# A change to a kernel

A Trainium2 kernel in raw Bass. Each change is traced through the code before it is run; then its result is given, and at the end why.

## The inputs

From the reference program:

~~~python
D_MODEL = 1024
BATCH = 1
SEQ = 256
DEPTH = 1
CTX_LEN = 256
GRID_W = 64
A_HEADS = 4
A_DK = 128
A_DV = 128
A_KW = A_HEADS * A_DK
A_VW = A_HEADS * A_DV
A_CHUNK = 64
B_WIDTH = 512
HYENA_ORDER = 2
HYENA_SHORT = 3
HYENA_EMB = 33
HYENA_BANDS = (HYENA_EMB - 1) // 2
HYENA_FFN = 64
HYENA_FAST_DECAY = 0.3
HYENA_SLOW_DECAY = 1.5
HYENA_TARGET = 1e-2
HYENA_SHIFT = 0.05
HYENA_L1_EPS = 1e-6
D_FF = 2816
N_MOD = 9
RMS_EPS = 1e-6
COL_V = 0
COL_FFW = COL_V + A_VW
COL_FBW = COL_FFW + A_KW
COL_Q = COL_FBW + A_KW
COL_G = COL_Q + A_KW
COL_HY = COL_G + A_VW
COL_MERGE = COL_HY + 3 * B_WIDTH
IN_COLS = COL_MERGE + 2 * D_MODEL
DEPTH_2 = 2
Q_BLOCK = 128
RET_CHUNK = 128
NORM_EPS = 1e-6
DIFF_HEADS = 4
DIFF_HEAD_DIM = 64
DIFF_V_DIM = 2 * DIFF_HEAD_DIM
DIFF_WIDTH = DIFF_HEADS * DIFF_V_DIM
PARTIAL_ROT_DIM = DIFF_HEAD_DIM // 4
PARTIAL_ROPE_THETA = 500000.0
RET_HEADS = 4
RET_KEY_DIM = 128
RET_VAL_DIM = 128
RET_WIDTH = RET_HEADS * RET_VAL_DIM
RET_ROPE_THETA = 10000.0
def setup_inputs(seed=0):
    out = dict(first_inputs(seed))
    for name, value in second_inputs(seed + 1).items():
        if name != "x":
            out[name + "_2"] = value
    return out
def setup_inputs(seed=0):
    import zlib
    import numpy as np
    out = dict(_drawn_inputs(seed))
    spreads = {}
    factors = {'ctx': 7.348,
     'c_ctx': 5.254,
     'hgrn_lb_logits': 8.0,
     'hyena_conv_b': 5.967,
     'hyena_freq1': 4.463,
     'hyena_freq2': 6.006,
     'diff_q_norm_2': 8.0,
     'diff_k_norm_2': 8.0,
     'diff_lam_q2_2': 8.0,
     'diff_subln_2': 5.293,
     'ret_group_norm_2': 7.334,
     'gqa_q_norm_2': 8.0,
     'gqa_k_norm_2': 8.0}
    for name, (base, spread) in spreads.items():
        noise = np.random.default_rng([zlib.crc32(name.encode()), seed]).standard_normal(out[name].shape)
        drawn = base * np.exp(spread * noise) if base else spread * noise
        out[name] = __import__('jax').numpy.asarray(drawn.astype(out[name].dtype))
    for name, factor in factors.items():
        out[name] = (out[name] * factor).astype(out[name].dtype)
    return out
~~~

## The kernel

This version passes the check below. Parts that the changes do not touch are left out, as marked.

~~~python
import math
from contextlib import ExitStack
import numpy as np
import concourse.bass as bass
from concourse import mybir
F32 = mybir.dt.float32
F32R = mybir.dt.float32r
U8 = mybir.dt.uint8
ALU = mybir.AluOpType
ACT = mybir.ActivationFunctionType
AX = mybir.AxisListType.X
ds = bass.ds
P = 128
T = 256
TT = T // P
D = 1024
KD = D // P
# ... lines 18 to 20 left out
LAYERS = 2
PANEL = 2048
COLS = PANEL // KD
ROWK = PANEL // D
SLOTS = 4
UNROLL = 4
# ... lines 27 to 34 left out
N_MOD, N_WIN = 9 * D // COLS, 6144 // COLS
N_UP, N_DOWN, N_BR, N_OUT = DFF // P, DFF // (P * ROWK), 512 // (P * ROWK), D // (P * ROWK)
G_MOD = 0
G_UP1 = G_MOD + N_MOD
# ... lines 39 to 45 left out
G_LAYER = G_DOWN2 + N_DOWN
N_PROJ, N_MIN, N_MOUT = 30, MLP // COLS, MLP // (P * ROWK)
# ... lines 48 to 50 left out
O_MOUT = O_MIN + N_MIN
PER_LAYER = O_MOUT + N_MOUT
PANELS = G_LAYER + LAYERS * PER_LAYER
# ... lines 54 to 64 left out
assert PER_LAYER % UNROLL == 0 and R_PER_LAYER % 2 == 0
# ... lines 66 to 76 left out
MATS, NMATS = columns(("ident", P), ("block64", P), ("after", P), ("before", P), ("rot_part", P), ("rot_axial", P),
                      ("rot_ret", P), ("fold", 2))
# ... lines 79 to 81 left out
def shape_constants():
    f4 = np.float32
# ... lines 84 to 90 stand in the diff
    def rotation(m, base, half):
        for i in range(half):
            m[base + half + i, base + i] = -1
            m[base + i, base + half + i] = 1
    for b in (0, 64):
        rotation(mats["rot_part"], b, 8)
        rotation(mats["rot_axial"], b, 16)
        rotation(mats["rot_axial"], b + 32, 16)
    rotation(mats["rot_ret"], 0, 64)
# ... lines 100 to 169 left out
    return {
        "mats": np.concatenate([mats[k] for k in MATS], 1),
# ... lines 172 to 178 left out
def build(nc, stream, xT, ctxT, vec1, vec2, lbrow, hyw, mats, tabs, masks, posemb, hyc, window, zT, spectra, out):
    with ExitStack() as ctx:
        def sb(name, shape, dt=F32):
            return ctx.enter_context(nc.sbuf_tensor(name, shape, dt))
        def sem(name):
            return ctx.enter_context(nc.semaphore(name))
        landing = sb("landing", [P, SLOTS, PANEL])
        whi, wlo = (sb(n, [P, 2, PANEL], F32R) for n in ("whi", "wlo"))
        xhi, xlo = (sb(n, [P, KD, 2 * T], F32R) for n in ("xhi", "xlo"))
        ahi, alo = (x[:, 0:2 * ROWK].rearrange("p (r k) t -> p r k t", k=ROWK) for x in (xhi, xlo))
        h = sb("h", [P, KD, T])
        big = sb("big", [P, 50, T])
# ... lines 191 to 197 stand in the diff
        mcol = sb("mcol", [P, 72, 2])
        scol = sb("scol", [P, 64])
        gains = sb("gains", [P, 8, KD])
        eps = sb("eps", [P, 2])
        rstd = sb("rstd", [P, 2, T])
        token_rstd = sb("token_rstd", [P, 2 * TT])
        ws = sb("ws", [P, 10880])
        ps = ctx.enter_context(nc.psum_tensor("ps", [P, 8, 512], F32))
# ... lines 206 to 219 left out
        def m1(name, i=0, n=1):
            a = VEC1[name][0] + i
            return v1[:, a:a + n]
        def m2(l, name, i=0, n=1):
            a = VEC2[name][0] + i
            return v2all[:, l, a:a + n]
        def mt(name):
            a = MATS[name][0]
            return mat[:, a:a + P]
# ... lines 229 to 233 left out
        mrow = W(4096, UNROLL, COLS)
# ... lines 235 to 272 left out
        VD = W(NTABS, TT, 512)
        VR = W(NTABS + 1024, TT, 512)
        VG = W(NTABS + 2048, TT, P)
# ... lines 276 to 300 left out
        smx = sb("smx", [P, 4, 8])
# ... lines 302 to 319 left out
        def lsem(name, n=0):
            s = sem(name)
            per[name] = n
# ... lines 323 to 335 stand in the diff
        dft_in = sem("dft_in")
        idft_in = sem("idft_in")
# ... lines 338 to 343 left out
        const_set = sem("const_set")
# ... lines 345 to 351 stand in the diff
        sums_out = lsem("sums_out", 9)
# ... lines 353 to 380 left out
        lam_mul, lam_mm, lam_exp, lam_set = (lsem("lam_" + n, 1) for n in ("mul", "mm", "exp", "set"))
        rp_sq, rp_sum, rp_rs = (lsem("rp_" + n, 4) for n in ("sq", "sum", "rs"))
        rp_n, rp_rot, rp_done = lsem("rp_n", 4), lsem("rp_rot", 6), lsem("rp_done", 6)
        sc_mm, sc_max, sc_exp, sc_w, sc_turn, sc_wT = (lsem("sc_" + n, 16) for n in ("mm", "max", "exp", "w", "turn", "wT"))
        pv_mm, pv_out = lsem("pv_mm", 8), lsem("pv_out", 8)
        rt_arg, rt_dec, rt_mm, rt_mul, rt_pv, rt_out = (lsem("rt_" + n, 4) for n in ("arg", "dec", "mm", "mul", "pv", "out"))
# ... lines 387 to 397 left out
        def panel_loop(eng, first, count, body):
            phase = first[1] if isinstance(first, tuple) else first
            g0 = first[0] if isinstance(first, tuple) else first
            if count >= 2 * UNROLL:
                with eng.Fori(0, count // UNROLL) as i:
# ... lines 403 to 409 left out
        def layer_panel(l, off):
            return (l * PER_LAYER + (G_LAYER + off), G_LAYER + off)
        block = ctx.enter_context(nc.Block())
        @block.sync
        def _(sp):
            sp.dma_start(v1[:], vec1).then_inc(vec_in, 16)
# ... lines 416 to 424 stand in the diff
                load(g, g % SLOTS)
            for b, (k, _) in enumerate(XHALVES):
                sp.wait_ge(layer_done, b + 1)
                sp.dma_start(out[:, k * T:(k + 2) * T], h[:, k:k + 2].rearrange("p k t -> p (k t)")).then_inc(out_done, 16)
            sp.wait_ge(out_done, 64)
        @block.gpsimd
        def _(pool):
# ... lines 432 to 447 stand in the diff
                    pool.wait_ge(xc_done, m + 1)
# ... lines 449 to 457 left out
                if n < len(LEVELS):
# ... lines 459 to 462 left out
                    pool.tensor_tensor(em.rearrange("p n (b s) -> p n b s", s=2 * hh), x, mid, ALU.subtract
                                    ).then_inc(lv_diff, 1)
                else:
                    x = XC[d][:].rearrange("p (g u) s -> p g u s", u=TT)
                    tot = x[:, :, 0, P:P + 1].to_broadcast([P, HEADS, P])
                    pool.tensor_tensor(em.rearrange("p (g u) s -> p g u s", u=TT)[:, :, 0], tot, x[:, :, 0, o:o + P],
# ... lines 469 to 475 stand in the diff
                high(g, g % SLOTS, g // SLOTS)
            diff(0)
            for j, g in enumerate(range(begin, end)):
                high(g, g % SLOTS, g // SLOTS)
# ... lines 480 to 482 left out
            whole = -(-end // UNROLL)
            for g in range(end, whole * UNROLL):
                high(g, g % SLOTS, g // SLOTS)
            with pool.Fori(whole, PANELS // UNROLL) as i:
                for j in range(UNROLL):
                    high(i * UNROLL + j, j, i)
            for g in range(PANELS - PANELS % UNROLL, PANELS):
                high(g, g % SLOTS, g // SLOTS)
        @block.vector
        def _(dve):
# ... lines 493 to 499 left out
            def lstep(ins):
# ... lines 501 to 511 stand in the diff
            def low_stage(first, n, last=True):
                panel_loop(dve, first, n if last else n - 1, lambda i, g, s: low(g + 1, (s + 1) % SLOTS))
            def part_low(src, r, r_phase, t):
                dve.wait_ge(act_hi, r + 1)
                v.tensor_tensor(alo[:, r_phase % 2, :, 0:t], src, ahi[:, r_phase % 2, :, 0:t].bitcast(F32),
                                ALU.subtract).then_inc(act_lo, 1)
            def row_stage(first, n, src, r0, r_phase, t, last=True, begun=False):
                if not begun:
                    part_low(src(0), r0, r_phase, t)
                g0, phase = first if isinstance(first, tuple) else (first, first)
                def body(i, g, s):
                    low(g + 1, (s + 1) % SLOTS)
                    part_low(src(i + 1), r0 + (i + 1), r_phase + (s - phase) % UNROLL + 1, t)
                panel_loop(dve, first, n - 1, body)
                if last:
                    low(g0 + n, (phase + n) % SLOTS)
                return g0 + n
            def norm_step(k, n, src, gain, shift, dst0):
# ... lines 530 to 535 left out
                if k >= 1:
# ... lines 537 to 540 left out
                    v.scalar_tensor_tensor(lo, tmp[:, j], shift(j), hi, ALU.add, ALU.subtract).then_inc(norm_lo, 1)
# ... lines 542 to 544 left out
            def residual(out0, end, add):
                for b in range(4):
                    if b < 3:
                        dve.wait_ge(sums_out, out0 + (b + 1))
                    else:
                        dve.wait_ge(panel_used, end)
                    add(b)
            def boundary(j, out0, end, add):
                gain = boundary_gain(j)
                def lows(b):
                    for k in XHALVES[b]:
                        dve.wait_ge(norm_hi, (5 + j) * KD + 2 * b + XHALVES[b].index(k) + 1)
                        v.scalar_tensor_tensor(xlo[:, k, 0:T], h[:, k], gain(k), xhi[:, k, 0:T].bitcast(F32), ALU.mult,
                                               ALU.subtract).then_inc(norm_lo, 1)
# ... lines 559 to 564 left out
            def fold(j, n=1):
# ... lines 566 to 571 left out
                last.then_inc(folded, 1)
            v.memset(ones[:], 1.0).then_inc(const_set, 1)
# ... lines 574 to 584 stand in the diff
                return lambda k: mcol[:, 8 * n + k, who:who + 1]
            def mod(n, who):
                return mcol[:, 8 * n:8 * n + 8, who]
            def sine_argument(n):
# ... lines 589 to 591 left out
                step(v.tensor_scalar(x, ps[0:64, 5, 0:T], m1(b)[0:64], m1(f)[0:64], ALU.add, ALU.mult))
                step(v.tensor_scalar(k, x, 1 / (2 * math.pi), ROUND, ALU.mult, ALU.add))
                step(v.tensor_scalar(k, k, ROUND, None, ALU.subtract))
# ... lines 595 to 611 left out
            def filter_step(q):
                if q in (F_MLP + 1, F_MLP + 3):
                    sine_argument((q - F_MLP) // 2)
                for o in range(2):
# ... lines 616 to 619 left out
                        inverse_norm(o)
                    if t in (6, 8, 10, 12):
# ... lines 622 to 635 stand in the diff
            for b in range(4):
                for k in (2 * b, 2 * b + 1):
# ... lines 638 to 654 left out
            dve.wait_ge(mod_added, 1 + N_MOD // UNROLL)
# ... lines 656 to 660 left out
            def up_stage(g0, which, t, last=True):
                def body(i, g, s):
                    low(g + 1, (s + 1) % SLOTS)
                    if isinstance(i, int) and i == N_UP - 1:
                        r0 = (R_DOWN1, R_DOWN2)[which]
                        part_low(hid_src(t)(0), r0, r0, t)
                    dve.wait_ge(silu_done, which * KFF + i + 1)
                    hid = hid_chunk(i, t)
# ... lines 669 to 674 stand in the diff
            def down1(b):
                for k in (2 * b, 2 * b + 1):
# ... lines 677 to 684 left out
            def win(i):
                low(G_WIN + i + 1, (G_WIN + i + 1) % SLOTS)
# ... lines 687 to 691 left out
            v.tensor_tensor(scol[:, 16:24], m1("logit0", 0, 8), m1("logit1", 0, 8), ALU.subtract).then_inc(lb_diff, 1)
            v.tensor_tensor(lrow[:, 0], lrow[:, 0], lrow[:, 1], ALU.subtract).then_inc(lb_diff, 1)
            dve.wait_ge(lb_sig, 2)
            v.tensor_scalar(scol[:, 24:32], scol[:, 16:24], -1.0, 1.0, ALU.mult, ALU.add).then_inc(lb_set, 1)
# ... lines 696 to 796 left out
            for o in range(2):
# ... lines 798 to 810 left out
                if o == 1:
                    part_low(chunk_src(Q0)(0), R_PA, R_PA, T)
                    low(G_PA + 1, (G_PA + 1) % SLOTS)
                    part_low(chunk_src(Q0)(1), R_PA + 1, R_PA + 1, T)
                dve.wait_ge(y_mm, o + 1)
                for c in range(4):
                    z, g = big[:, ZC[0] + c], big[:, ZC[1 + o] + c]
                    step(v.scalar_tensor_tensor(z, z, m1("hy_bias", 4 * o + c), ps[:, 6 + c // 2, (c % 2) * T:(c % 2 + 1) * T],
# ... lines 819 to 826 left out
            low(G_PB, G_PB % SLOTS)
            part_low(chunk_src(ZC[0])(0), R_PB, R_PB, T)
            dve.wait_ge(panel_used, G_PA + N_BR)
# ... lines 830 to 843 left out
            def scaled_add(col, b0):
# ... lines 845 to 847 left out
                                                      ALU.mult, ALU.add)
                    last.then_inc(h_set, 1)
                return add
            residual(6, G_OUT1 + N_OUT, scaled_add(mcolumn(5, 0), 0))
            norm(4, h, gcol(4), mcolumn(6, 0), 0)
            dve.wait_ge(small_in, 32)
            v.tensor_tensor(gains[:, 0], m1("final", 0, KD), m2(0, "attn_norm", 0, KD), ALU.mult).then_inc(final_set, 1)
            up_stage(G_UP2, 1, T)
            dve.wait_ge(hid_done, 2 * KFF)
            row_stage(G_DOWN2, N_DOWN, hid_src(T), R_DOWN2, R_DOWN2, T, begun=True)
# ... lines 858 to 864 left out
            for l in range(LAYERS):
                link[0], link[1] = l, 0
                def low_next(i):
                    low(l * PER_LAYER + (G_LAYER + i + 1), (G_LAYER + i + 1) % SLOTS)
# ... lines 869 to 884 left out
                def evict(i):
                    dve.wait_ge(panel_used, l * PER_LAYER + (G_LAYER + i + 1))
# ... lines 887 to 898 left out
                def lam_parts():
                    v.tensor_tensor(scol[:, 32:34], m2(l, "lam_q", 0, 2), m2(l, "lam_k", 0, 2), ALU.mult).then_inc(lam_mul, 1)
                    v.tensor_tensor(scol[:, 34:35], m2(l, "subln"), m2(l, "one_less"), ALU.mult)
                def lam_whole():
# ... lines 903 to 905 left out
                    v.tensor_tensor(scol[:, 36:37], scol[:, 36:37], m2(l, "lam_init"), ALU.subtract).then_inc(lam_set, 1)
# ... lines 907 to 1012 left out
                dve.wait_ge(panel_used, branch_end(0))
# ... lines 1014 to 1022 left out
                dve.wait_ge(panel_used, branch_end(1))
# ... lines 1024 to 1047 left out
                def relu(i, j):
                    dve.wait_ge(panel_used, first[0] + 1 + i)
# ... lines 1050 to 1080 left out
        def _(act):
# ... lines 1082 to 1103 left out
            def boundary(j):
                gain = boundary_gain(j)
                def high(b):
                    act.wait_ge(res_done, 4 * j + b + 1)
                    for k in XHALVES[b]:
                        a.activation(xhi[:, k, 0:T], h[:, k], ACT.Identity, scale=gain(k)).then_inc(norm_hi, 1)
# ... lines 1110 to 1137 left out
            def norm_high(k, n, shift, dst0):
                tmp = bigf[:, 4096:4096 + KD * T].rearrange("p (k t) -> p k t", t=T)
                act.wait_ge(norm_scaled, n * KD + k + 1)
                a.activation(xhi[:, k, dst0:dst0 + T], tmp[:, k], ACT.Identity, bias=shift(k)).then_inc(norm_hi, 1)
# ... lines 1142 to 1146 left out
            def first_high(src, r_phase, t, free):
                act.wait_ge(x_free, free)
                a.activation(ahi[:, r_phase % 2, :, 0:t], src(0), ACT.Identity).then_inc(act_hi, 1)
            def up_stage(g0, which, t):
                def body(i, g, s):
                    if isinstance(i, int) and i == N_UP - 1:
                        act.wait_ge(hid_done, which * KFF + ROWK)
                        first_high(hid_src(t), (R_DOWN1, R_DOWN2)[which], t, which + 1)
                    act.wait_ge(panel_used, g + 1)
                    a.activation(hid_chunk(i, t), ps[:, 2 * ((s - g0) % UNROLL), 0:t], ACT.Silu).then_inc(silu_done, 1)
                panel_loop(act, g0, N_UP, body)
            def row_stage(first, n, src, r_phase, t, ready=None, begun=False):
                g0, phase = first if isinstance(first, tuple) else (first, first)
                skip = 1 if begun else 0
                def body(i, g, s):
                    if ready is not None:
                        ready(i + skip)
                    act.wait_ge(panel_used, g - 1)
                    j = (r_phase + (s - phase) % UNROLL) % 2
                    a.activation(ahi[:, j, :, 0:t], src(i + skip), ACT.Identity).then_inc(act_hi, 1)
                rest = (g0 + skip, phase + skip) if isinstance(first, tuple) else first + skip
# ... lines 1168 to 1170 left out
            act.dma_start(mat[:], mats).then_inc(small_in, 16)
            act.dma_start(hyin[0:64], hyw).then_inc(hy_in, 16)
            act.dma_start(zfeat, zT).then_inc(hy_in, 16)
            act.dma_start(hwindow.rearrange("p u c -> p (u c)"), window).then_inc(hy_in, 16)
            act.dma_start(ws[:, FILT:FILT + 2048], hyc[:, 0:2048]).then_inc(hy_in, 16)
# ... lines 1176 to 1188 stand in the diff
            def filter_step(q):
                if q in (F_MLP + 1, F_MLP + 3):
# ... lines 1191 to 1193 left out
                for o in range(2):
                    t = q - F_ORDER - o * F_STEPS
                    if t == 2:
                        act.wait_ge(win_mul, 2 * (o + 1))
# ... lines 1198 to 1218 stand in the diff
            act.wait_ge(const_set, 3)
            for b in range(4):
# ... lines 1221 to 1234 left out
            act.wait_ge(mod_turned, N_MOD)
# ... lines 1236 to 1239 left out
            up_stage(G_UP1, 0, 2 * T)
# ... lines 1241 to 1250 left out
            def win(i):
                act.wait_ge(panel_used, G_WIN + i + 1)
                two = ps[:, i % 4 if i < N_FIRST else 4 + i % 2].rearrange("p (u n) -> p u n", n=COLS)
                ctx_two = ps[:, 4 + i % 2].rearrange("p (u n) -> p u n", n=COLS)
                if i < 2:
                    a.activation(Vx[:, :, i * COLS:(i + 1) * COLS], two, ACT.Identity)
                    last = a.activation(Vc[:, :, i * COLS:(i + 1) * COLS], ctx_two, ACT.Identity)
# ... lines 1258 to 1268 left out
            a.activation(scol[:, 16:24], scol[:, 16:24], ACT.Sigmoid).then_inc(lb_sig, 1)
            a.activation(lrow[:, 0], lrow[:, 0], ACT.Sigmoid).then_inc(lb_sig, 1)
            log_exp()
            for d in range(2):
# ... lines 1273 to 1281 left out
                a.activation(s0[d], ps[:, 2 + d].rearrange("p (g e) -> p g e", e=P), ACT.Identity).then_inc(cst_out, 1)
# ... lines 1283 to 1306 left out
            a.activation(chunks(G0, 4), chunks(G0, 4), ACT.Silu).then_inc(gate1_on, 1)
# ... lines 1308 to 1311 left out
            a.activation(uT, ps[:, 0:2], ACT.Identity).then_inc(uT_done, 1)
# ... lines 1313 to 1319 left out
            a.activation(uT, ps[:, 0:2], ACT.Identity).then_inc(uT_done, 1)
# ... lines 1321 to 1340 left out
            for l in range(LAYERS):
# ... lines 1342 to 1347 left out
                a.activation(token_rstd[:], ps[:, 5, 0:2 * TT], ACT.Identity).then_inc(token_set, 1)
# ... lines 1349 to 1351 left out
                def projected(i):
                    act.wait_ge(panel_used, l * PER_LAYER + (G_LAYER + i + 1))
# ... lines 1354 to 1360 left out
                def lam_parts():
                    a.activation(scol[:, 48:56], m2(l, "decay", 0, 8), ACT.Exp)
                    act.wait_ge(lam_mm, at(lam_mm, l, 1))
                    a.activation(scol[:, 38:40], ps[:, 4, 0:2], ACT.Exp).then_inc(lam_exp, 1)
# ... lines 1365 to 1408 left out
                def retained(f):
                    act.wait_ge(rt_pv, at(rt_pv, l, f + 1))
                    a.activation(big[:, RQ + f], ps[:, 1, 0:T], ACT.Identity).then_inc(rt_out, 1)
# ... lines 1412 to 1429 left out
                def branch_high(n, i):
                    g, j = O_BR + n * N_BR + i, R_LAYER + RO_BR + n * N_BR + i
                    act.wait_ge(panel_used, layer_panel(l, g)[0] - 1)
                    a.activation(ahi[:, j % 2, :, 0:T], chunk_src(BRANCHES[n][0])(i), ACT.Identity).then_inc(act_hi, 1)
# ... lines 1434 to 1445 left out
                a.activation(chunks(RG, 4), chunks(RG, 4), ACT.Silu).then_inc(gate_on, 1)
# ... lines 1447 to 1475 left out
        def _(pe):
            mm = nc.tensor.matmul
# ... lines 1478 to 1495 left out
            def row_panel(s, r, outs, t, first, last, by_banks=False, beside=None, order=range(KD)):
                for n, j in enumerate(order):
                    out, opens = outs[j]
                    for k in range(ROWK):
                        w = slice(k * D + j * P, k * D + (j + 1) * P)
                        ins = product(out, whi[:, s % 2, w], wlo[:, s % 2, w], ahi[:, r % 2, k, 0:t], alo[:, r % 2, k, 0:t],
# ... lines 1502 to 1507 left out
            def streamed(s, outs, x0, t, base, token=False, order=range(KD)):
                for n, k in enumerate(order):
                    pe.wait_ge(norm_lo, base + (n + 1))
                    for c, (out, opens) in enumerate(outs):
                        w = slice(k * COLS, (k + 1) * COLS) if token else slice(k * COLS + c * P, k * COLS + (c + 1) * P)
                        x = slice(x0 + c * P, x0 + (c + 1) * P) if token else slice(x0, x0 + t)
                        a = whi[:, s % 2, w], wlo[:, s % 2, w]
# ... lines 1515 to 1517 left out
            def boundary_sums(j):
                pe.wait_ge(folded, j + 1)
                for n in range(2 if j == 0 else 1):
                    last = mm(ps[:, 6 + n, 0:T], ones[:], squares_of[n][:, 0, 0:T], start=True, stop=True)
                last.then_inc(summed, 1)
            def last_panel(s, outs, t):
                for k in range(KD):
                    for c, (out, opens) in enumerate(outs):
                        w = slice(k * COLS + c * P, k * COLS + (c + 1) * P)
                        last = product(out, whi[:, s % 2, w], wlo[:, s % 2, w], xhi[:, k, 0:t], xlo[:, k, 0:t],
# ... lines 1528 to 1535 left out
                    return [(ps[:, b0 + j // 2, (j % 2) * T:(j % 2 + 1) * T], j % 2 == 0) for j in range(KD)]
                return [(ps[:, j, 0:t], True) for j in range(KD)]
# ... lines 1538 to 1544 stand in the diff
                one(0, g0, phase % UNROLL, True, False)
                between()
                nxt = (g0 + 1, phase + 1) if isinstance(first, tuple) else g0 + 1
                panel_loop(pe, nxt, n - 2, lambda i, g, s: one(i + 1, g, s, False, False))
                one(n - 1, g0 + (n - 1), (phase + n - 1) % UNROLL, False, True)
            def norm_sum(n, bank, b, sq):
                pe.wait_ge(sq_done, sq)
                for k in (2 * b, 2 * b + 1):
                    x = bigf[:, (n % 2) * 2048 + k * T:(n % 2) * 2048 + (k + 1) * T]
                    last = mm(ps[:, bank, 0:T], ones[:], x, start=k == 0, stop=k == KD - 1, skip_group_check=True)
                if b == 3:
                    last.then_inc(sum_done, 1)
# ... lines 1557 to 1563 stand in the diff
                    if isinstance(i, int) and i == N_UP - 1:
                        last = last_panel(s, [(o, True) for o in outs], t)
                    elif isinstance(i, int) and i == 0 and base is not None:
# ... lines 1567 to 1569 left out
                    last.then_inc(panel_used, 1)
                for i in range(UNROLL):
                    one(i, g0 + i, (g0 + i) % UNROLL, False)
# ... lines 1573 to 1587 stand in the diff
                if q == F_MLP:
                    pe.wait_ge(hy_in, 64)
                    mm(ps[0:64, 5, 0:T], hw1, zfeat[0:33], start=True, stop=True).then_inc(fl_mm, 1)
                if q == F_MLP + 2:
                    pe.wait_ge(fl_sin, 1)
                    mm(ps[0:64, 5, 0:T], hw2, h2[0:64], start=True, stop=True).then_inc(fl_mm, 1)
                for o in range(2):
                    t = q - F_ORDER - o * F_STEPS
                    if t in (0, 1):
# ... lines 1597 to 1602 left out
                        for d in range(2):
                            last = mm(ps[:, 6 + d], h2[0:64, t * P:(t + 1) * P], hw3[:, (2 * o + d) * 512:(2 * o + d + 1) * 512],
                                      start=True, stop=True)
                        last.then_inc(h3_mm, 1)
                    if t == 3:
                        pe.wait_ge(abs_done, o + 1)
                        for x in range(4):
                            last = mm(ps[:, 5], ones[:], absk[:, x * 512:(x + 1) * 512], start=x == 0, stop=x == 3)
                        last.then_inc(l1_mm, 1)
                    if 4 <= t < 12:
# ... lines 1613 to 1617 left out
                        for d in range(2):
                            last = mm(ps[:, 6 + m % 2], fdft[:, d, u, m * P:(m + 1) * P], kern[:, u, d], start=u + d == 0,
                                      stop=u + d == 2)
                        if u:
# ... lines 1622 to 1633 stand in the diff
                    filter_step(i * UNROLL + j)
                turn(i, UNROLL - 1)
# ... lines 1636 to 1641 left out
            for i in range(4, N_MOD // UNROLL):
                mod_group(i)
            pe.wait_ge(norm_lo, 2 * KD)
            up_stage(G_UP1, 0, 2 * T)
# ... lines 1646 to 1649 left out
            row_stage(G_DOWN1, N_DOWN, R_DOWN1, R_DOWN1, sums(0, 2 * T), 2 * T, by_banks=True, beside=both_sums)
            both_sums(2)
# ... lines 1652 to 1658 stand in the diff
                if i >= 6:
                    last = feature_panel(s, halves_of(bank), 0, T)
                else:
                    if i >= 2:
                        pe.wait_ge(win_out, i - 1)
                    both = [ps[:, 4 + i % 2, 0:COLS], ps[:, 4 + i % 2, COLS:2 * COLS]]
                    if i == 0:
                        streamed(s, opened([ps[:, bank, 0:COLS], ps[:, bank, COLS:2 * COLS]]), 0, COLS, 2 * KD, token=True)
                        streamed(s, opened(both), T, COLS, 3 * KD, token=True).then_inc(panel_used, 1)
                        return
                    token_panel(s, both, T, COLS)
                    if i < 2:
                        last = token_panel(s, [ps[:, bank, 0:COLS], ps[:, bank, COLS:2 * COLS]], 0, COLS)
                    else:
                        last = feature_panel(s, halves_of(bank), 0, T)
                last.then_inc(panel_used, 1)
# ... lines 1675 to 1677 left out
            for d, order in enumerate(("after", "before")):
# ... lines 1679 to 1683 left out
                mm(ps[:, far], mt(order), lgc[:, far], start=True, stop=True)
                mm(ps[:, near], mt(order), lgc[:, near], start=True, stop=False)
                mm(ps[:, near], ones[:], lgc[:, far], start=False, stop=True).then_inc(csum_done, 1)
                win(N_FIRST + 2 * d + 1)
                pe.wait_ge(ckey_done, d + 1)
                for g in range(HEADS):
                    for u in range(TT):
                        last = mm(ps[:, 2 + d, g * P:(g + 1) * P], sc[d][:, u, g * P:(g + 1) * P], Vc[:, u, g * P:(g + 1) * P],
# ... lines 1692 to 1730 left out
            for o in range(2):
# ... lines 1732 to 1739 left out
                if o == 0:
                    pe.wait_ge(osq_done, 1)
                    for g in range(HEADS):
                        last = mm(halves_of(6 + g // 2)[g % 2], ones[:], EMf[0][:, g * T:(g + 1) * T], start=True, stop=True)
                    last.then_inc(osum_done, 1)
                pe.wait_ge(uT_done, o + 1)
                for m in range(4):
                    for u in range(TT):
                        last = mm(ps[:, m], dft[:, u, m * P:(m + 1) * P], uT[:, u], start=u == 0, stop=u == 1)
# ... lines 1749 to 1752 left out
                for m in range(4):
                    if m % 2 == 0:
                        pe.wait_ge(pf_done, 2 * o + m // 2 + 1)
                    for c in range(4):
                        f = (Pf, Pi)[m // 2][:, m % 2, c * P:(c + 1) * P]
                        last = mm(halves_of(6 + c // 2)[c % 2], f, idft[:, m], start=m == 0 and c % 2 == 0, stop=m == 3,
                                  skip_group_check=True)
# ... lines 1760 to 1769 left out
            for l in range(LAYERS):
                def turn_rstd():
                    pe.wait_ge(inv_done, 2 * l + 1)
                    for u in range(TT):
                        last = mm(ps[:, 5, 2 * u:2 * u + 2], rstd[0:1, 0, u * P:(u + 1) * P], ones[0:1, 0:2], start=True, stop=True)
                    last.then_inc(turned_rstd, 1)
                def lam_sums():
# ... lines 1777 to 1783 stand in the diff
                        pe.wait_ge(proj_out, at(proj_out, l, i - 1 - N_VALUES))
                    s, j = (G_LAYER + i) % UNROLL, i if i < 4 else i % 2
                    if i == 0:
                        last = streamed(s, opened(halves_of(j)), 0, COLS, (5 + 2 * l) * KD, token=True, order=K_ORDER)
                    elif i < N_VALUES:
                        n = COLS if i < 4 else P
                        last = token_panel(s, [ps[:, j, 0:n], ps[:, j, COLS:COLS + n]], 0, n)
                    else:
                        last = feature_panel(s, halves_of(j), 0, T)
                    last.then_inc(panel_used, 1)
                def head_sums(n):
                    c, w = ROPES[n][:2]
                    pe.wait_ge(rp_sq, at(rp_sq, l, n + 1))
                    for x in range(w):
                        last = mm(halves_of(2 + x // 2)[x % 2], mt("block64"), nsq[:, x], start=True, stop=True)
                    last.then_inc(rp_sum, 1)
                def head_rotate(n, out):
# ... lines 1801 to 1807 left out
                    for x in range(w):
                        last = mm(halves_of(4 + x // 2)[x % 2], mt(rot), big[:, c + x], start=True, stop=True)
# ... lines 1810 to 1840 left out
                def attend(p):
# ... lines 1842 to 1844 left out
                    for m in range(1 if p < 4 else 2):
                        for k in range(TT):
                            if p < 4:
                                out_, val = ps[:, 7, 0:T], VD[:, k, p * P:(p + 1) * P]
                            else:
                                kv = (p - 4) // 2
                                out_, val = ps[64 * m:64 * m + 64, 7, 0:T], VG[:, k, kv * 64:kv * 64 + 64]
# ... lines 1852 to 1886 left out
                for x in range(4):
                    last = mm(halves_of(4 + x // 2)[x % 2], ones[:], nsq[:, x], start=True, stop=True)
                last.then_inc(sub_sum, 1)
                pe.wait_ge(rt_out, at(rt_out, l, HEADS))
                for x in range(4):
                    last = mm(halves_of(6 + x // 2)[x % 2], ones[:], big[:, RQ + x], start=True, stop=True)
# ... lines 1893 to 1897 left out
                def retention_squares():
                    pe.wait_ge(gn_sq, at(gn_sq, l, 1))
                    for x in range(4):
                        last = mm(halves_of(4 + x // 2)[x % 2], ones[:], nsq[:, x], start=True, stop=True)
# ... lines 1902 to 1905 left out
                branch_stage(2, by_banks=True)
# ... lines 1907 to 1913 stand in the diff
                    if isinstance(i, int) and i == 0:
                        last = streamed(s, opened(outs), 0, T, (6 + 2 * l) * KD, order=K_ORDER)
                    elif isinstance(i, int) and i == N_MIN - 1:
# ... lines 1917 to 1919 left out
                    last.then_inc(panel_used, 1)
# ... lines 1921 to 1928 left out
def _column_panels(w, cols):
    w = w[:, cols] if cols is not None else w
    n = w.shape[1] // COLS
    return w.reshape(KD, P, n, COLS).transpose(2, 1, 0, 3).reshape(n, P, PANEL)
def _row_panels(w):
    n = w.shape[0] // (P * ROWK)
    return w.reshape(n, ROWK, P, D).transpose(0, 2, 1, 3).reshape(n, P, PANEL)
# ... lines 1936 to 1945 left out
def kernel(**inputs):
# ... lines 1947 to 1968 left out
    vec2 = []
# ... lines 1970 to 2000 left out
~~~

## The check

Each version is built for the chip and then run in the instruction-level simulator with its race detector on. The run must end, and the outputs must be finite and agree with the reference within bounds. A version can fail by a data race, a semaphore race, a deadlock, NaN or inf, wrong values, a read of memory that it has not written, or a refusal by the build. The simulator fills memory that was never written with NaN and refuses most reads of bytes that still belong to an earlier tile.

## Change 1, to the kernel above

~~~diff
--- before.py
+++ after.py
@@ -84,7 +84,8 @@
     p = np.arange(P)
     mats = {n: np.zeros((P, k), f4) for n, (_, k) in MATS.items()}
     mats["ident"][:] = np.eye(P)
-    mats["fold"][0:4] = np.tile(np.eye(2), (2, 1))
+    mats["fold"][p % 32 == 0, 0] = 1
+    mats["fold"][p % 32 == 1, 1] = 1
     mats["block64"][:] = (p[:, None] // 64 == p[None] // 64)
     mats["after"][:] = p[:, None] > p[None]
     mats["before"][:] = p[:, None] < p[None]
@@ -191,7 +192,7 @@
         bigf = big[:].rearrange("p c t -> p (c t)")
         v1 = sb("v1", [P, NV1])
         v2all = sb("v2all", [P, LAYERS, NV2])
-        cst = sb("cst", [P, 4 * (KD - 1) + P], F32R)
+        cst = sb("cst", [P, KD, 32])
         mat = sb("mat", [P, NMATS])
         msk = sb("msk", [P, 2 * len(LEVELS) + 1, P], U8)
         ones = sb("ones", [P, P])
@@ -323,13 +324,13 @@
             return s
         landed = [sem(f"landed{i}") for i in range(SLOTS)]
         hi_done = sem("hi_done")
-        hi_act = sem("hi_act")
         lo_done = sem("lo_done")
         panel_used = sem("panel_used")
         act_hi = sem("act_hi")
         act_lo = sem("act_lo")
         vec_in = sem("vec_in")
         small_in = sem("small_in")
+        v2all_in = sem("v2all_in")
         mask_landed, mask_set = sem("mask_landed"), sem("mask_set")
         x_in = sem("x_in")
         lb_in = sem("lb_in")
@@ -345,7 +346,7 @@
         dve_chain, act_chain = sem("dve_chain"), sem("act_chain")
         dve_link = lsem("dve_link", DVE_LINKS)
         act_link = lsem("act_link", ACT_LINKS)
-        c_silu, c_split, c_zero = sem("c_silu"), sem("c_split"), sem("c_zero")
+        c_silu, c_zero = sem("c_silu"), sem("c_zero")
         mod_copied, mod_turned, mod_added = sem("mod_copied"), sem("mod_turned"), sem("mod_added")
         cols_set = sem("cols_set")
         h_set = sem("h_set")
@@ -416,9 +417,14 @@
             for g in range(SLOTS):
                 sp.dma_start(landing[:, g], stream[g]).then_inc(landed[g], 16)
             def load(g, s):
-                sp.wait_ge(lo_done, g - (SLOTS - 1))
+                if isinstance(g, int) and g < N_MOD + SLOTS:
+                    sp.wait_ge(panel_used, g - (SLOTS - 1))
+                else:
+                    sp.wait_ge(lo_done, g - (N_MOD + SLOTS - 1))
                 sp.dma_start(landing[:, s], stream[ds(g, 1)].rearrange("a p n -> p (a n)")).then_inc(landed[s], 16)
-            with sp.Fori(1, PANELS // UNROLL) as i:
+            for g in range(SLOTS, N_MOD + SLOTS):
+                load(g, g % SLOTS)
+            with sp.Fori(N_MOD // UNROLL + 1, PANELS // UNROLL) as i:
                 for j in range(UNROLL):
                     load(i * UNROLL + j, j)
             for g in range(PANELS - PANELS % UNROLL, PANELS):
@@ -432,16 +438,13 @@
             pool.wait_ge(const_set, 3)
             def high(g, s, turn, n=PANEL):
                 pool.wait_ge(landed[s], (turn + 1) * 16)
-                if not isinstance(g, int) or g >= 2:
+                if not isinstance(g, int) or g >= N_MOD + 2:
                     pool.wait_ge(panel_used, g - 1)
                 hi, panel = whi[:, s % 2], landing[:, s]
                 pool.tensor_tensor(hi[:, 0:P], panel[:, 0:P], ones[:], ALU.mult)
                 pool.tensor_scalar(hi[:, P:n], panel[:, P:n], 1.0, 0.0, ALU.mult, ALU.add).then_inc(hi_done, 1)
-            for g in range(UNROLL):
-                high(g, g, 0, PANEL // 2)
-            with pool.Fori(1, N_MOD // UNROLL) as i:
-                for j in range(UNROLL):
-                    high(i * UNROLL + j, j, i, PANEL // 2)
+            for g in range(N_MOD, N_MOD + UNROLL):
+                high(g, g % SLOTS, g // SLOTS)
             def diff(m):
                 d, n = levels[m]
                 if m < 2:
@@ -469,7 +472,7 @@
                                     ALU.subtract).then_inc(lv_diff, 1)
             begin, end = G_WIN + N_FIRST + 8, G_PA + 1
             whole = begin // UNROLL
-            with pool.Fori(N_MOD // UNROLL, whole) as i:
+            with pool.Fori(N_MOD // UNROLL + 1, whole) as i:
                 for j in range(UNROLL):
                     high(i * UNROLL + j, j, i)
             for g in range(whole * UNROLL, begin):
@@ -501,11 +504,9 @@
                 link[1] += 1
                 ins.then_inc(dve_link, 1)
                 dve.wait_ge(dve_link, at(dve_link, link[0], link[1]))
-            def low(g, s, halved=False):
-                dve.wait_ge(hi_done, g + 1)
-                if halved:
-                    dve.wait_ge(hi_act, g + 1)
-                if not isinstance(g, int) or g >= 2:
+            def low(g, s):
+                dve.wait_ge(hi_done, g - (N_MOD - 1))
+                if not isinstance(g, int) or g >= N_MOD + 2:
                     dve.wait_ge(panel_used, g - 1)
                 v.tensor_tensor(wlo[:, s % 2], landing[:, s], whi[:, s % 2].bitcast(F32), ALU.subtract
                                 ).then_inc(lo_done, 1)
@@ -574,11 +575,7 @@
             v.memset(eps[:, 0:1], EPS).then_inc(const_set, 1)
             v.memset(eps[:, 1:2], EPS2).then_inc(const_set, 1)
             v.memset(mcol[:], 0.0).then_inc(mod_added, 1)
-            v.memset(cst[:].bitcast(F32), 0.0).then_inc(c_zero, 1)
-            dve.wait_ge(c_silu, 2)
-            cs = scol[:, 0:2 * KD].rearrange("p (k b) -> p k b", b=2)
-            cparts = cst[:, 0:4 * KD].rearrange("p (k b) -> p k b", b=4)
-            v.tensor_tensor(cparts[:, :, 2:4], cs, cparts[:, :, 0:2].bitcast(F32), ALU.subtract).then_inc(c_split, 1)
+            v.memset(cst[:], 0.0).then_inc(c_zero, 1)
             def gcol(n):
                 return lambda k: gains[:, n, k:k + 1]
             def mcolumn(n, who):
@@ -622,14 +619,12 @@
                         normed_spectrum(o, t // 2 - 3)
             def mod_group(i, beside=lambda j: None):
                 for j in range(UNROLL):
-                    low(i * UNROLL + j + 1, (j + 1) % SLOTS, i * UNROLL + j + 1 < N_MOD)
                     beside(j)
                     filter_step(i * UNROLL + j)
                 dve.wait_ge(mod_turned, i * UNROLL + UNROLL)
                 v.tensor_tensor(mcol[:, ds(i * 8, 8), :], ps[:, 4, 0:16].rearrange("p (c b) -> p c b", b=2),
                                 m1("mod_b", 0, 72)[:, ds(i * 8, 8)].unsqueeze(2).to_broadcast([P, 8, 2]), ALU.add
                                 ).then_inc(mod_added, 1)
-            low(0, 0, True)
             for i in range(3):
                 mod_group(i)
             dve.wait_ge(x_in, 48)
@@ -669,6 +664,7 @@
                     bank = 2 * ((s - g0) % UNROLL) + 1
                     v.tensor_tensor(hid, hid, ps[:, bank, 0:t], ALU.mult).then_inc(hid_done, 1)
                 panel_loop(dve, g0, N_UP, body)
+            low(G_UP1, G_UP1 % SLOTS)
             up_stage(G_UP1, 0, 2 * T)
             dve.wait_ge(hid_done, KFF)
             row_stage(G_DOWN1, N_DOWN, hid_src(2 * T), R_DOWN1, R_DOWN1, 2 * T, begun=True)
@@ -1176,13 +1172,10 @@
             act.dma_start(h[:].rearrange("p k t -> p (k t)"), xT).then_inc(x_in, 16)
             act.dma_start(ws[:, 2048:2048 + POS], posemb).then_inc(x_in, 16)
             act.dma_start(ws[:, 0:2048], ctxT).then_inc(x_in, 16)
-            act.dma_start(v2all[:], vec2.rearrange("l p n -> p l n")).then_inc(small_in, 16)
+            act.dma_start(v2all[:], vec2.rearrange("l p n -> p l n")).then_inc(v2all_in, 16)
             act.wait_ge(vec_in, 16)
-            a.activation(scol[:, 0:2 * KD], m1("c", 0, 2 * KD), ACT.Silu).then_inc(c_silu, 1)
-            act.wait_ge(c_silu, 1)
             act.wait_ge(c_zero, 1)
-            a.activation(cst[:, 0:4 * KD].rearrange("p (k b) -> p k b", b=4)[:, :, 0:2],
-                         scol[:, 0:2 * KD].rearrange("p (k b) -> p k b", b=2), ACT.Identity).then_inc(c_silu, 1)
+            a.activation(cst[:, :, 0:2], m1("c", 0, 2 * KD).rearrange("p (k b) -> p k b", b=2), ACT.Silu).then_inc(c_silu, 1)
             def spill(o):
                 act.wait_ge(kf_done, 4 * (o + 1))
                 act.dma_start(spectra[o], Kst.rearrange("p m c -> p (m c)")).then_inc(kf_out, 16)
@@ -1198,21 +1191,12 @@
                         a.activation(absk, kern.rearrange("p u d c -> p (u d c)"), ACT.Abs).then_inc(abs_done, 1)
                     if t == 13 and o == 0:
                         spill(o)
-            def high(g, s, turn):
-                act.wait_ge(landed[s], (turn + 1) * 16)
-                if not isinstance(g, int) or g >= 2:
-                    act.wait_ge(panel_used, g - 1)
-                a.activation(whi[:, s % 2, PANEL // 2:], landing[:, s, PANEL // 2:], ACT.Identity).then_inc(hi_act, 1)
             def mod_group(i, beside=lambda j: None):
                 for j in range(UNROLL):
                     act.wait_ge(panel_used, i * UNROLL + (G_MOD + j + 1))
-                    a.activation(mrow[0:4, j], ps[0:4, j % 2, 0:COLS], ACT.Identity).then_inc(mod_copied, 1)
-                    if i * UNROLL + j + 2 < N_MOD:
-                        high(i * UNROLL + j + 2, (j + 2) % SLOTS, i + (j + 2) // SLOTS)
+                    a.activation(mrow[:, j], ps[:, j % 2, 0:COLS], ACT.Identity).then_inc(mod_copied, 1)
                     beside(j)
                     filter_step(i * UNROLL + j)
-            high(0, 0, 0)
-            high(1, 1, 0)
             for i in range(3):
                 mod_group(i)
             act.wait_ge(x_in, 48)
@@ -1538,7 +1522,7 @@
             def row_stage(first, n, r0, r_phase, outs, t, by_banks=False, between=lambda: None, beside=None, order=range(KD)):
                 g0, phase = first if isinstance(first, tuple) else (first, first)
                 def one(i, g, s, begins, ends):
-                    pe.wait_ge(lo_done, g + 1)
+                    pe.wait_ge(lo_done, g - (N_MOD - 1))
                     pe.wait_ge(act_lo, r0 + i + 1)
                     row_panel(s, r_phase + (s - phase) % UNROLL, outs, t, begins, ends, by_banks and ends,
                               beside if ends else None, order).then_inc(panel_used, 1)
@@ -1557,7 +1541,7 @@
             def up_stage(g0, which, t, base=None):
                 def one(i, g, s, reused):
                     j = (s - g0) % UNROLL
-                    pe.wait_ge(lo_done, g + 1)
+                    pe.wait_ge(lo_done, g - (N_MOD - 1))
                     if reused:
                         pe.wait_ge(hid_done, i + (which * KFF - UNROLL + 1))
                     outs = [ps[:, 2 * j, 0:t], ps[:, 2 * j + 1, 0:t]]
@@ -1573,15 +1557,15 @@
                 panel_loop(pe, g0 + UNROLL, N_UP - UNROLL, lambda i, g, s: one(i + UNROLL, g, s, True))
             def halves_of(b):
                 return [ps[:, b, 0:T], ps[:, b, T:2 * T]]
-            pe.wait_ge(c_split, 1)
+            pe.wait_ge(c_silu, 1)
             def turn(i, j):
                 pe.wait_ge(mod_copied, i * UNROLL + (j + 1))
                 if j == 0:
                     pe.wait_ge(mod_added, i + 1)
-                pe.wait_ge(small_in, 32)
-                fold = mat[0:4, MATS["fold"][0]:MATS["fold"][0] + 2]
+                pe.wait_ge(small_in, 16)
+                fold = mat[:, MATS["fold"][0]:MATS["fold"][0] + 2]
                 for c in range(2):
-                    last = mm(ps[:, 4, 4 * j + 2 * c:4 * j + 2 * c + 2], mrow[0:4, j, c * P:(c + 1) * P], fold, start=True,
+                    last = mm(ps[:, 4, 4 * j + 2 * c:4 * j + 2 * c + 2], mrow[:, j, c * P:(c + 1) * P], fold, start=True,
                               stop=True)
                 last.then_inc(mod_turned, 1)
             def filter_step(q):
@@ -1622,12 +1606,13 @@
                             last.then_inc(kf_mm, 1)
             def mod_group(i):
                 for j in range(UNROLL):
-                    pe.wait_ge(lo_done, i * UNROLL + (G_MOD + j + 1))
+                    pe.wait_ge(landed[j], (i + 1) * 16)
+                    if i * UNROLL + j >= 2:
+                        pe.wait_ge(mod_copied, i * UNROLL + j - 1)
                     for k in range(KD):
-                        c, w = cst[:, 4 * k:4 * k + P], slice(k * COLS, (k + 1) * COLS)
-                        out_ = ps[:, j % 2, 0:COLS]
-                        mm(out_, c, whi[:, j % 2, w], start=k == 0, stop=False)
-                        last = mm(out_, c, wlo[:, j % 2, w], start=False, stop=k == KD - 1)
+                        q = 32 * (k % 4)
+                        last = mm(ps[q:q + 32, j % 2, 0:COLS], cst[:, k], landing[:, j, k * COLS:(k + 1) * COLS], start=k < 4,
+                                  stop=k >= 4, skip_group_check=True)
                     last.then_inc(panel_used, 1)
                     if j:
                         turn(i, j - 1)
@@ -1652,7 +1637,7 @@
             both_sums(3)
             def win(i):
                 g, s = G_WIN + i, (G_WIN + i) % UNROLL
-                pe.wait_ge(lo_done, g + 1)
+                pe.wait_ge(lo_done, g - (N_MOD - 1))
                 if i >= 4:
                     pe.wait_ge(win_out, i - 3 if i < N_FIRST else i - 1)
                 bank = i % 4 if i < N_FIRST else 4 + i % 2
@@ -1777,7 +1762,7 @@
                     pe.wait_ge(lam_mul, at(lam_mul, l, 1))
                     mm(ps[:, 4, 0:2], ones[:], scol[:, 32:34], start=True, stop=True).then_inc(lam_mm, 1)
                 def proj(i):
-                    pe.wait_ge(lo_done, l * PER_LAYER + (G_LAYER + i + 1))
+                    pe.wait_ge(lo_done, l * PER_LAYER + (G_LAYER - N_MOD + i + 1))
                     if 4 <= i < N_VALUES + 2:
                         pe.wait_ge(value_out, at(value_out, l, i - 3 if i < 6 else i - 1))
                     elif i >= N_VALUES + 2:
@@ -1907,7 +1892,7 @@
                 row_stage(layer_panel(l, O_OUT), N_OUT, rl + RO_OUT, R_LAYER + RO_OUT, sums(4), T, by_banks=True, order=K_ORDER)
                 mfirst = layer_panel(l, O_MIN)
                 def up(i, g, s):
-                    pe.wait_ge(lo_done, g + 1)
+                    pe.wait_ge(lo_done, g - (N_MOD - 1))
                     if not isinstance(i, int) or i >= 4:
                         pe.wait_ge(relu_done, at(relu_done, l, 0) + (i - 3))
                     outs = halves_of((s - mfirst[1]) % 4)
~~~

### Trace

1. Hunks, in the diff's order.
 - `fold`: ones at rows p%32==0 (column 0) and p%32==1 (column 1), instead of rows 0:4.
 - `cst`: becomes F32 `[P, KD, 32]`.
 - Semaphores: `hi_act` and `c_split` go; `v2all_in` appears.
 - SP `load`: panels 4..39 wait on `panel_used`, later ones on shifted `lo_done`.
 - Pool `high`: starts at panel 36. `Fori` starts at 10.
 - DVE `low`: `hi_done` shifted by 36; the `halved` form goes.
 - DVE: `cst` memset is kept, the split is removed; modulation `low` calls go; `low(G_UP1, ...)` is added before `up_stage`.
 - ACT: the `vec2` DMA now increments `v2all_in`; SiLU writes `cst[:, :, 0:2]`; `high` is removed; `mrow` is copied on 128 partitions.
 - PE: `lo_done` waits shifted by 36; `turn` waits `small_in` 16 and uses 128 rows; modulation matmuls read `landing` directly into PSUM banks 0 and 1 by quadrant.

2. Numbers. COLS = 2048/8 = 256, so N_MOD = 9216/256 = 36 and G_UP1 = 36. Nine groups of four panels.

3. Can a load overwrite a panel still being read? `sp.wait_ge(panel_used, g - (SLOTS - 1))`: g=4 waits 1, so panel 0 is done. g=20 waits 17, covering panels 0..16. g=39 waits 36, so panel 35 is done. g=40 waits `lo_done` 40-39 = 1, the low of panel 36, and that low itself waits `hi_done` 1. Both readers of slot 0 are finished.

4. `landed` counts. PE `pe.wait_ge(landed[j], (i + 1) * 16)`: i=0 waits 16, i=8 waits 144. Pool for panels 36..39 uses turn 36//4 = 9, so it waits 160, the tenth load of that slot. The `Fori` then takes i=10, panel 40, waiting 176. No panel is skipped or taken twice.

5. `whi` and `wlo` reuse. Panels 36 and 37 skip the `panel_used` wait, since g < 38; nothing touched either slot earlier, because the modulation no longer uses them. Panel 38 waits `panel_used` 37, so panel 36 has been consumed. The same arithmetic holds in `low`. `low(36)` was formerly called by the last modulation group; `low(G_UP1, G_UP1 % SLOTS)` now supplies it, and PE's wait becomes `lo_done` 36-35 = 1. The up loop continues with `low(g + 1)`, so the count stays one per panel.

6. `cst`: who writes before PE reads? DVE memset increments `c_zero`; ACT waits `c_zero` 1 and `vec_in` 16, writes columns 0:2 with SiLU and increments `c_silu`; PE waits `c_silu` 1. ACT's wait orders the memset before that increment, so the zeros are covered too. Columns 2..31 are defined zeros.

7. Quadrant accumulation. k=0..3 write partitions 0, 32, 64, 96 with start=True; k=4..7 add into the same quadrants. Would one start clear a neighbour's partial sum? The Trainium skill's PSUM page gives the zero region as the bank times the 32-partition quadrants written, so the four groups are independent. Its TensorE page allows column tiles at starts 0/32/64/96, and all four use the full row range, so the different-row-tile hazard does not arise. Both operands are fp32, and 256 columns fit in a bank.

8. Bank reuse. Panel g waits `mod_copied` g-1: g=2 waits 1 (panel 0 copied), g=35 waits 34 (panel 33 copied). That is the previous user of bank g%2. ACT reads a bank only after `panel_used` g+1, attached to the eighth matmul.

9. `mrow` and fold. ACT writes `mrow[:, j]` on 128 partitions; `turn` waits `mod_copied`. ACT's next write of that row waits a later panel, which PE issues after `turn(i, j)`. Partitions q and q+1 hold the two columns' partial sums, and the new fold sums four of each: the right value. Whether another buffer shares ws columns 4096..5119 on partitions 4..127 lies in left-out lines.

10. The semaphore split. Before, two printed DMAs raised `small_in`: `act.dma_start(mat[:], mats).then_inc(small_in, 16)` and the `vec2` DMA, totalling 32. Now only `mats` does; `vec2` raises `v2all_in`. `turn` waits `small_in` 16, which is met and covers `fold`.

11. Who else waits on `small_in`? The vector stream, after `norm(4, h, gcol(4), mcolumn(6, 0), 0)`, holds the printed and unchanged line `dve.wait_ge(small_in, 32)`, followed by `gains[:, 0]` from `m2(0, "attn_norm", 0, KD)`. The printed increments now stop at 16. Could it be rescued by a wait that was changed elsewhere? No hunk touches that region, and no line of the diff waits on `v2all_in`. Unchanged lines cannot use it, since the name did not exist before.

12. Could a left-out line raise `small_in` a third time? The old `turn` took 32 as proof that `mats` had landed, which fits exactly the two printed DMAs; no third increment is printed. If one existed, the 32 could be reached without `vec2`, and `v2all` would be read with no wait on its DMA's own semaphore. The printed lines give 16 against 32.

13. Following the wait through. VectorE stops there, before `up_stage(G_UP2, 1, T)`. That stage's remaining `low` calls and its `hid` products never issue. PE waits for `lo_done` or `hid_done` that no other engine raises, ACT waits on `panel_used`, SP's loads wait on `lo_done`, and SP never reaches the final `out_done`. Nothing downstream can raise `small_in`. The run cannot end.

14. Ranking. The modulation rewrite holds up: load order, shifted counts, PSUM quadrants and fold all close. The stranded `small_in` wait is certain on every schedule under the printed increments. The missing `v2all_in` wait could matter, if at all, only past that point. The forecast is a hang on the vector queue.

Verdict before the run: it deadlocks (chance of passing: 4 in 100).

### Result

The version deadlocked.

~~~text
DeadlockException: Deadlock detected!
simulate(): machine quiescent with 43 timeline(s) still parked — deadlock:
  core 0 I-1291: parked on SemWait { wait: SyncWait { sync_type: semaphore, id: 110, ant_name: Some("small_in"), wait_mode: sem_ge_imm, wait_value: Some(32), wait_reg: None }, receive_overhead_ns: 7 }
  core 0 I-15913: parked on SemWait { wait: SyncWait { sync_type: semaphore, id: 105, ant_name: Some("lo_done"), wait_mode: sem_ge_reg, wait_value: None, wait_reg: Some("SP_tmp_154") }, receive_overhead_ns: 0 }
  core 0 I-15967: parked on SemWait { wait: SyncWait { sync_type: semaphore, id: 106, ant_name: Some("panel_used"), wait_mode: sem_ge_reg, wait_value: None, wait_reg: Some("Activation_tmp_3586") }, receive_overhead_ns: 4 }
  core 0 I-338: parked on SemWait { wait: SyncWait { sync_type: semaphore, id: 106, ant_name: Some("panel_used"), wait_mode: sem_ge_reg, wait_value: None, wait_reg: Some("Pool_tmp_335") }, receive_overhead_ns: 35 }
  core 0 I-8394: parked on SemWait { wait: SyncWait { sync_type: semaphore, id: 105, ant_name: Some("lo_done"), wait_mode: sem_ge_imm, wait_value: Some(67), wait_reg: None }, receive_overhead_ns: 29 }
[cut]
~~~

## Trying a fix

Steps 10, 11 and 13 found this fault: I-1291 is parked on `small_in` at 32, and PE's `lo_done` 67 (panel 102) follows. The repair waits for the `vec2` DMA where `m2` is first printed, on `v2all_in` at 16. The message is cut.

~~~diff
--- before.py
+++ after.py
@@ -847,5 +847,5 @@
             residual(6, G_OUT1 + N_OUT, scaled_add(mcolumn(5, 0), 0))
             norm(4, h, gcol(4), mcolumn(6, 0), 0)
-            dve.wait_ge(small_in, 32)
+            dve.wait_ge(v2all_in, 16)
             v.tensor_tensor(gains[:, 0], m1("final", 0, KD), m2(0, "attn_norm", 0, KD), ALU.mult).then_inc(final_set, 1)
             up_stage(G_UP2, 1, T)
~~~

The `vec2` DMA raises `v2all_in` to 16, so the wait ends and orders the landing before the read of `v2all`. `mats` stays covered by the wait on `small_in` in `turn`. The shifted counts reach panel 102, where only the missing low holds PE. Left out lines may still read `v2all` earlier, relying on the old wait in `turn`, or hold an unshifted count in the layers, which never ran. A pass is much the likelier outcome. Chance of passing: 90 in 100.

The patched version passed the check.

The pass confirms that the one stranded wait was the only fault that the check finds; the version was not run on a chip. The patch cures it: the wait can be met and again orders the landing of `v2all` before the read of `m2`. It gives up no part of the change and adds no order beyond what that read needs. The forecast's worries about left-out lines were guesses, and the check found no such fault. No run tested the other hunks alone.

## Why change 1 failed

A wait for at least a count passes only if the increments reach that count; this follows from the code, and the runs bear it out. Before the change the two loads gave 16 + 16, so a count of 32 proved that both had landed, for `turn` and for VectorE alike. After it only the `mats` load raises `small_in`, to 16, while VectorE's unchanged wait still asks for 32. A chip would hang too (not run): the Trainium skill's hang guide lists unsatisfiable semaphore waits as a cause.

The trace in hindsight. Steps 10 and 11 decided it and hold; step 13's chain fits the message.

Step 12 could not exclude an increment in left-out lines; the failing run settles that none brings the count to 32. Step 9 left open whether another buffer shares the wider `mrow` bytes; the patched version, which differs only in one wait, passed, so the check found no fault there. The quadrant matmuls and shifted counts of steps 3 to 8 passed the same check; on a chip they are not run.

To carry over. When a change moves one DMA's completion to a new semaphore, recount the old one's total and compare it with every wait on it on every engine, including waits far from the edited hunks; see that every reader of the moved data is ordered after the new semaphore's full count, by its own wait or through an engine that has waited.
